# A change to a kernel

A Trainium2 kernel in raw Bass. Each change is traced through the code before it is run; then its result is given, and at the end why.

## The inputs

From the reference program:

~~~python
D_MODEL = 1024
BATCH = 1
SEQ = 256
DEPTH = 2
HEAD_DIM = 64
ROPE_DIM = HEAD_DIM // 4
ROPE_THETA = 500000.0
NORM_EPS = 1e-6
Q_BLOCK = 128
A_HEADS = D_MODEL // 128
A_WIDTH = A_HEADS * HEAD_DIM
A_PATTERNS = ((128, 1), (512, 4), (2048, 16))
B_WIDTH = D_MODEL - A_WIDTH
B_GROUP = 16
B_GROUPS = B_WIDTH // B_GROUP
B_STATE = 64
DT_MIN = 1e-3
DT_MAX = 1e-1
C_HEADS = D_MODEL // HEAD_DIM
C_NOPE = HEAD_DIM - ROPE_DIM
C_VDIM = HEAD_DIM
C_LATENT = D_MODEL // 4
IDX_HEADS = 8
IDX_DIM = 64
TOPK_MAX = 256
C_SPLITS = (C_HEADS * ROPE_DIM, C_HEADS * C_NOPE, C_LATENT, ROPE_DIM, IDX_HEADS * IDX_DIM, IDX_DIM)
C_IN = sum(C_SPLITS) + IDX_HEADS
FF_DENSE = ((8 * D_MODEL // 3 + 127) // 128) * 128
N_EXPERTS = 8
TOP_K_EXPERTS = 2
FF_EXPERT = 7 * D_MODEL // 2
kernel_name = 'hybrid_dilated_s5_dsa_moe_adaln'
~~~

The reference program's inputs, by name, type and shape:

~~~text
x: float32 [1, 256, 1024]
c: float32 [1, 1024]
w_ada: float32 [2, 1024, 6144]
b_ada: float32 [2, 6144]
g_mix: float32 [2, 1024]
g_ffn: float32 [2, 1024]
g_final: float32 [1024]
e_w_in: float32 [1, 1024, 2048]
e_w_out: float32 [1, 1024, 1024]
s5_a_re: float32 [1, 32, 64]
s5_a_im: float32 [1, 32, 64]
s5_log_dt: float32 [1, 32]
s5_b_re: float32 [1, 32, 64, 16]
s5_b_im: float32 [1, 32, 64, 16]
s5_c_re: float32 [1, 32, 16, 64]
s5_c_im: float32 [1, 32, 16, 64]
s5_d: float32 [1, 32, 16]
s5_w_glu: float32 [1, 512, 512]
s5_b_glu: float32 [1, 512]
ff_w_gate: float32 [1, 1024, 2816]
ff_w_up: float32 [1, 1024, 2816]
ff_w_down: float32 [1, 2816, 1024]
o_w_in: float32 [1, 1024, 1880]
o_w_out: float32 [1, 1024, 1024]
mla_g_kv: float32 [1, 256]
mla_w_uk: float32 [1, 256, 16, 48]
mla_w_uv: float32 [1, 256, 16, 64]
moe_w_router: float32 [1, 1024, 8]
moe_b_router: float32 [1, 8]
moe_w_gate: float32 [1, 8, 1024, 3584]
moe_w_up: float32 [1, 8, 1024, 3584]
moe_w_down: float32 [1, 8, 3584, 1024]
~~~

## The kernel

This version passes the check below. Parts that the changes do not touch are left out, as marked.

~~~python
import numpy as np
from contextlib import ExitStack
import concourse.bass as bass
from concourse import mybir
F32 = mybir.dt.float32
F32R = mybir.dt.float32r
U32 = mybir.dt.uint32
I32 = mybir.dt.int32
ALU = mybir.AluOpType
ACT = mybir.ActivationFunctionType
AX = mybir.AxisListType
P = 128
D = 1024
S = 256
NT = S // P
KD = D // P
# ... lines 17 to 30 left out
FF = 2816
FW = 512
FB = (FF + FW - 1) // FW
FL = FF - (FB - 1) * FW
# ... lines 35 to 40 left out
NCI = 4
NS0, NS1 = 5, 7
# ... lines 43 to 53 left out
C_ID, C_ONE, C_TRI = 0, P, 2 * P
# ... lines 55 to 96 left out
        self.eng, self.sem, self.n = eng, sem, 0
# ... lines 98 to 114 left out
def trunk(nc, A, out):
    ctx = ExitStack()
    with ctx:
        def sb(name, shape, dt=F32):
            return ctx.enter_context(nc.sbuf_tensor(name, shape, dt))
        def sem(name):
            return ctx.enter_context(nc.semaphore(name))
        cst = sb("cst", [P, NC])
        h = sb("h", [P, NT, D])
        gate_row = sb("gate_row", [P, 2, D])
        ring = sb("ring", [P, NS0, SLOT])
# ... lines 126 to 129 left out
        mod_b = sb("mod_b", [P, 2, KD])
# ... lines 131 to 141 left out
        y_rows = nc.dram_tensor("y_rows", (P + 2 * S, D), F32, kind="Internal").ap()
        hn_rows = nc.dram_tensor("hn_rows", (S, D), F32, kind="Internal").ap()
        AT_UT, AT_ADA, AT_WIDE, AT_WORK = 0, KD * S, KD * S + 6 * D, KD * S + 6 * D + 2 * SLOT
# ... lines 145 to 149 left out
        ada = at("ada", AT_ADA, [P, 6 * D])
        phase_buf = at("phase_buf", AT_WIDE, [P, 2, SLOT])
        work = at("work", AT_WORK, [P, WORK])
        ring_more = at("ring_more", AT_UT, [P, NS1 - NS0, SLOT])
        w_hi = at("w_hi", AT_WIDE, [P, NB, CHUNK], F32R)
        w_lo = at("w_lo", AT_WIDE + NB * CHUNK, [P, NB, CHUNK], F32R)
        ps = [ctx.enter_context(nc.psum_tensor(f"ps{i}", [P, 512], F32)) for i in range(8)]
        ident = cst[:, C_ID:C_ID + P]
# ... lines 158 to 182 left out
        hn = W0.take(NT, D)
        qk_tok = hn
# ... lines 185 to 192 left out
        WA = Region(ada, 6 * D)
# ... lines 194 to 228 left out
        x_in = sem("x_in")
# ... lines 230 to 234 left out
        bias_in = sem("bias_in")
        tables_in = sem("tables_in")
        dt_ready = sem("dt_ready")
        cs_ready = sem("cs_ready")
# ... lines 239 to 245 stand in the diff
        part_ready = sem("part_ready")
        gemv_steps, gemv_done = sem("gemv_steps"), sem("gemv_done")
        hi_ready, lo_ready, chunk_done = sem("hi_ready"), sem("lo_ready"), sem("chunk_done")
        dve_steps, act_steps, pool_steps = sem("dve_steps"), sem("act_steps"), sem("pool_steps")
        c_ready = sem("c_ready")
        mod_summed = sem("mod_summed")
        mod_ready = sem("mod_ready")
        gate_ready = sem("gate_ready")
        h_ready = sem("h_ready")
        rms_ready = sem("rms_ready")
        hn_ready = sem("hn_ready")
# ... lines 257 to 266 left out
        kn_ready = sem("kn_ready")
        v_ready = sem("v_ready")
        idxT_done = sem("idxT_done")
        idxT_ready = sem("idxT_ready")
# ... lines 271 to 277 stand in the diff
        member_ready = sem("member_ready")
        pos_done = sem("pos_done")
        sel_ready = sem("sel_ready")
        gather_done = sem("gather_done")
# ... lines 282 to 292 left out
        experts_done = sem("experts_done")
# ... lines 294 to 307 left out
        W1.take(2 * KD * S - NT * D)
        assert W1.at >= NT * D + 2 * KD * S
# ... lines 310 to 320 left out
        WA1 = Region(ada, 6 * D)
        qT1 = WA1.take(8, S)
        kT1 = WA1.take(8, S)
        v1 = WA1.take(NT, D)
# ... lines 325 to 328 left out
        W2 = Region(work, WORK, NT * D + 2 * KD * S)
# ... lines 330 to 334 left out
        W3 = Region(work, WORK, NT * D)
# ... lines 336 to 342 left out
        y_sb = W3.take(D)
        y_hi = at("y_hi", AT_WORK + W3.at, [P, D], F32R)
        y_lo = at("y_lo", AT_WORK + W3.at - D, [P, D], F32R)
        W3.take(D)
# ... lines 347 to 364 left out
        final_y = hn
# ... lines 366 to 368 left out
        fills = [0] * NS1
        users = {"weights": 0, "ada": 0, "gemv": 0, "split": 0}
        last = [None] * NS1
        def slot_ap(s):
            return ring[:, s, :] if s < NS0 else ring_more[:, s - NS0, :]
        def push(slot, pieces, user):
            before = last[slot]
            fills[slot] += 16 * len(pieces)
            chunks = users["split"]
            users[user] += NCI if user == "split" else 1
            last[slot] = (user, users[user])
            stream.append((slot, pieces, before))
            return slot, fills[slot], chunks
        def block_ap(slot, k, n):
            return slot_ap(slot)[:, 0:k * n].rearrange("p (k n) -> p k n", k=k)
        n_item = [0]
        def item(srcs, k, n, user):
            s = n_item[0] % NS0
# ... lines 387 to 390 left out
        def ada_item(layer, sec, half, user="ada"):
            a = sec * D + half * 512
            got = item(w_ada[layer, :, a:a + 512], KD, 512, user)
            ada_items.append((got, (layer * 6 + sec) * KD + half * 4))
# ... lines 395 to 397 left out
        for sec, half in HALVES[:4]:
# ... lines 399 to 402 left out
        for sec, half in HALVES[4:]:
            ada_item(0, sec, half)
        e_out = [item(A["e_w_out"][0, :, i * 512:(i + 1) * 512], KD, 512, "weights") for i in range(2)]
        def ff_pieces(kind, b, slot, n=FW):
            if kind in ("gate", "up"):
                return [(block_ap(slot, KD, n), kp(A["ff_w_" + kind][0])[:, :, bass.ds(b * FW, n)])]
            return [(block_ap(slot, n // P, D), kp(A["ff_w_down"][0, bass.ds(b * FW, n), :]))]
        FFK = ("gate", "down", "up")
        ff_slot = {k: (n_item[0] + j) % NS0 for k, j in (("gate", 0), ("up", 1), ("down", 3))}
# ... lines 412 to 422 left out
        for (sec, half), back in zip(HALVES1[2:8], (3, 1) * 3):
# ... lines 424 to 432 left out
        for k in FFK:
            fills[ff_slot[k]] += 16 * (FB - 1)
        users["split"] += CB * (FB - 1)
# ... lines 436 to 438 left out
        ff_last = ff_static(("down",), FB - 1, FL)
        NQI, NCK, NQ0, NQ1 = IH * HD, LAT + ROPE + HD + IH, 256 + 2 * NOPE, 7 * NOPE
        o_w_in = kp(A["o_w_in"][0])
        def o_item(n, *cols):
            s = n_item[0] % NS0
# ... lines 444 to 449 left out
        o_qi = o_item(NQI, (1296, NQI))
        o_ck = o_item(NCK, (1024, LAT + ROPE), (1808, HD + IH))
        o_q = [o_item(NQ0, (0, NQ0)), o_item(NQ1, (NQ0, NQ1)), o_item(NQ1, (NQ0 + NQ1, NQ1))]
        s = n_item[0] % NS0
# ... lines 454 to 458 left out
        for sec, half in HALVES1[8:]:
# ... lines 460 to 463 left out
        moe_order = [(n_item[0] + j) % NS0 for j in range(NS0)]
        moe_slot = lambda m: (moe_order + list(range(NS0, NS1)))[m % NS1]
# ... lines 466 to 468 left out
        for b in range(1, MB):
            moe_items += [("gate", b), ("up", b), ("down", b - 1)]
        moe_items += [("down", MB - 1)]
        NI = len(moe_items)
        assert NI % NS1 == 0
        PER = NI // NS1
        CE = NCI * NI
        moe_at = {it: i for i, it in enumerate(moe_items)}
        def ff_chunk_of(n):
            return lambda slot, c: (slot_ap(slot)[:, 2 * c * n:(2 * c + 2) * n], P)
        def ff_half_chunk(slot, c):
            return slot_ap(slot)[:, c * 512:(c + 1) * 512], P
        def moe_chunk(slot, c):
            return slot_ap(slot)[:, c * CHUNK:(c + 1) * CHUNK], P
        def y_slot_of(b):
            return slot_ap(moe_slot(NI - NS1))[:, b * D:(b + 1) * D]
        used = {"weights": weights_used, "ada": ada_done, "gemv": gemv_done, "split": lo_ready}
# ... lines 486 to 517 left out
        exp_ready = sem("exp_ready")
        rden_ready = sem("rden_ready")
        p_ready = sem("p_ready")
        pT_done = sem("pT_done")
# ... lines 522 to 534 stand in the diff
                slot, pieces, before = entry
                if before is not None:
                    sp.wait_ge(used[before[0]], before[1])
                for dst, src in pieces:
                    sp.dma_start(dst, src).then_inc(fill[slot], 16)
# ... lines 540 to 552 left out
            def ff_load(k, b, n=FW):
                pieces = ff_pieces("down", b - 1, ff_slot[k]) if k == "down" else ff_pieces(k, b, ff_slot[k], n)
                for dst, src in pieces:
                    sp.dma_start(dst, src).then_inc(fill[ff_slot[k]], 16)
# ... lines 557 to 559 left out
            mid_at = {(2 + i // 2, ("down", "up")[i % 2]): e for i, e in enumerate(static_mid)}
            for b in range(2, FB):
                for k in FFK:
                    sp.wait_ge(lo_ready, (b - 2) * CB + (ff_chunks1 + ff_chunk[k] + NCI))
                    ff_load(k, b, FW if b < FB - 1 else FL)
# ... lines 565 to 568 left out
            def moe_load(m, j, e):
                kind, b = moe_items[m]
                s = moe_slot(m)
                if kind == "down":
                    src = A["moe_w_down"][0, bass.ds(e, 1), b * 512 + j * 256:b * 512 + (j + 1) * 256, :]
                    dst = block_ap(s, 4, D)[:, 2 * j:2 * j + 2, :]
# ... lines 575 to 578 left out
            for m in range(NS0):
# ... lines 580 to 584 left out
            for m in range(NS0, NS1):
                for j in range(2):
                    moe_load(m, j, 0)
            def moe_wait(m, j, e):
                sp.wait_ge(lo_ready, e * CE + (moe_c0 + NCI * (m - NS1) + 2 * (j + 1)))
            with sp.Fori(0, E - 1) as e:
                for m in range(NS1, NI):
# ... lines 592 to 594 left out
                for m in range(NS1):
# ... lines 596 to 598 left out
            for m in range(NS1, NI):
# ... lines 600 to 602 left out
            m_back = NI - NS1
            y_slot = slot_ap(moe_slot(m_back)).rearrange("p (b d) -> p b d", d=D)
            moe_wait(m_back + NS1, 1, E - 1)
# ... lines 606 to 624 left out
        def _(pool):
# ... lines 626 to 689 left out
            pool.wait_ge(hn_ready, NT * 2)
# ... lines 691 to 694 left out
            pool.wait_ge(hn_ready, NT * 4)
            pool.dma_start(hn_rows.rearrange("(t p) d -> p t d", p=P), hn).then_inc(rows_stored, 16)
# ... lines 697 to 705 left out
            pool.wait_ge(h_ready, 12)
            pool.dma_start(gate_row[:, 0, :], A["g_final"].unsqueeze(0).broadcast_to([P, D])).then_inc(late_in, 16)
# ... lines 708 to 714 left out
        def _(pe):
            mm = nc.tensor.matmul
# ... lines 717 to 721 left out
            def mm3(o, xh, xl, wh, wl, start, stop):
                mm(o, xh, wh, start=start, stop=False)
                mm(o, xh, wl, start=False, stop=False)
                return mm(o, xl, wh, start=False, stop=stop)
            def tr(o, i):
                n = i.shape[0]
                return nc.tensor.transpose(o, i, ident[0:n, 0:n])
            def s5_transposes():
                pe.wait_ge(s5_pads, 8)
                for i, bank in enumerate((5, 6, 7, 4)):
                    if i == 3:
                        pe.wait_ge(mod_ready, 1)
                    pad = (b_pad, c_pad)[i // 2]
                    for t in range(4):
                        w = tr(ps[bank][:, t * P:(t + 1) * P], pad[:, i % 2, t, :])
                    w.then_inc(s5_padT, 1)
            def matvec(i, bank):
                (ap, got), row = ada_items[i]
                arrived(got)
                for k in range(KD):
                    j = 32 * (k % 4)
                    w = mm(ps[bank][j:j + 32, :], c_col[:, k:k + 1].broadcast_to([P, 32]), ap[:, k, :],
                           start=k < 4, stop=False, tile_position=(0, j))
                    if k == 0:
                        release(w)
                for q in range(4):
                    j = 32 * q
# ... lines 749 to 754 stand in the diff
                    w = mm(ps[bank][:, c + q:c + q + 1], part[:, q * P:(q + 1) * P], sel_col, start=True, stop=True)
                return w
            def gemv_columns(i, bank, c):
                row = ada_items[i][1]
                mm(ps[bank][:, c:c + 4], bias_rows[0:BROWS, :], ident[0:BROWS, row:row + 4], start=True, stop=False)
                for q in range(4):
                    w = mm(ps[bank][:, c + q:c + q + 1], parts1[:, i - 12, q * P:(q + 1) * P], ones[:, 0:1],
                           start=False, stop=q == 3)
                return w
            def gemv_gate(i, bank):
                pe.wait_ge(gemv_done, i - 11)
                row = ada_items[i][1]
                mm(ps[bank][:, :], ones, parts1[:, i - 12, :], start=True, stop=False)
                for q in range(4):
                    w = mm(ps[bank][:, q * P:(q + 1) * P], ident[0:BROWS, row + q:row + q + 1].broadcast_to([BROWS, P]),
                           bias_rows[0:BROWS, :], start=False, stop=q == 3)
                w.then_inc(mod_summed, 1)
            def gate_of(i, part, bank):
                pe.wait_ge(part_ready, i + 1)
                mm(ps[bank][:, :], sel_col.broadcast_to([P, P]), part, start=True, stop=True).then_inc(mod_summed, 1)
            def norm(n, t, base=0):
                pe.wait_ge(hn_ready, NT * n + t + 1)
                for k in range(KD):
                    w = tr(ps[base + 2 * t + k // 4][:, (k % 4) * P:(k % 4 + 1) * P], hn[:, t, k * P:(k + 1) * P])
                    if k % 4 == 3:
                        w.then_inc(hnT_done, 1)
            def norm_first():
                for t in range(NT):
                    pe.wait_ge(hn_ready, t + 1)
                    for k in range(KD):
                        c = (k % 2) * S + t * P
                        w = tr(ps[k // 2][:, c:c + P], hn[:, t, k * P:(k + 1) * P])
                        if t == NT - 1 and k % 2:
                            w.then_inc(hnT_done, 1)
            def arrived(got):
                pe.wait_ge(fill[got[0]], got[1])
            def scores_pair(n, qT_, kT_, pair, first=False):
                if not first:
                    pe.wait_ge(max_ready, n)
                for t in range(NT):
                    for i in range(2):
                        r = slice(HD * i, HD * i + HD)
                        w = mm(ps[i][:, KOFF[t]:KOFF[t] + KEYS[t]], qT_[r, pair, t * P:(t + 1) * P],
# ... lines 798 to 809 left out
            def weigh_pair(n, v, pair, cat0):
# ... lines 811 to 814 left out
                for cols, keys, tile_, first, last_ in ((slice(0, P), slice(0, P), 0, True, True),
                                                        (slice(P, S), slice(P, S), 0, True, False),
                                                        (slice(P, S), slice(S, KW), 1, False, True)):
                    for i in range(2):
                        hd = slice((2 * pair + i) * HD, (2 * pair + i + 1) * HD)
                        w = mm(o[HD * i:HD * i + HD, cols], v[:, tile_, hd], pT[:, (n + i) % 2, keys], start=first, stop=last_)
# ... lines 821 to 826 left out
            mm(ps[6][:, 0:G_S5], row_one, row_dt, start=True, stop=True).then_inc(dt_ready, 1)
# ... lines 828 to 839 left out
            columns_of(3, parts0[:, 3, :], 4, 12).then_inc(mod_summed, 1)
# ... lines 841 to 843 left out
            def s_proj(c):
# ... lines 845 to 847 left out
                for k in range(KD):
                    w = mm(ps[2 + c // 2][:, (c % 2) * S:(c % 2 + 1) * S], ap[:, k, c * P:(c + 1) * P], uT[:, k, :],
# ... lines 850 to 852 left out
            def qkv(s):
# ... lines 854 to 864 left out
                w = mm(ps[(0, 2, 0)[i] + t][:, :], uT[:, k, t * P:(t + 1) * P], ap[:, k, :], start=k == 0, stop=k == KD - 1)
# ... lines 866 to 870 left out
            def drive(j):
# ... lines 872 to 879 left out
                for i in range(2):
                    w = mm(ps[(6, 4, 5)[j % 3]][:, i * S:(i + 1) * S], s5_bT[r, i, j // 4, :], s_inT[r, j // 4, :], start=True,
# ... lines 882 to 928 left out
            def ada_step(i):
                part = parts_b[:, i % 2, :]
                if i < 4:
                    columns_of(4 + i, part, 7, 4 * i).then_inc(mod_summed, 1)
                else:
                    if i == 4:
                        pe.wait_ge(mod_ready, 2)
# ... lines 936 to 938 left out
            def glu():
# ... lines 940 to 942 left out
                for c in range(4):
                    for k in range(4):
                        w = mm(ps[6 + c // 2][:, (c % 2) * S:(c % 2 + 1) * S], ap[:, k, c * P:(c + 1) * P], s5_y[:, k, :],
# ... lines 946 to 966 left out
            def e_out_part(n, t, ks):
                ap, got = e_out[n]
                arrived(got)
                for k in ks:
                    w = mm(ps[2 * n + t][:, :], catT[:, k, t * P:(t + 1) * P], ap[:, k, :], start=k == 4, stop=k == 3)
# ... lines 972 to 989 left out
            norm(1, 0, 4)
            e_out_part(1, 1, (0, 1, 2, 3))
            pending[0] = 2
            def chunk_mm(q, c, outs, xh, xl, ks, rhs, n, first, final, signal=True):
                pe.wait_ge(lo_ready, q + 1)
# ... lines 995 to 998 left out
                w.then_inc(chunk_done, 1)
# ... lines 1000 to 1007 left out
            def rows_of(q, bank, n, t, norm_n):
                for c in range(NCI):
                    pe.wait_ge(lo_ready, q + c + 1)
                    if c % 2 == 0:
                        pe.wait_ge(x_ready, 4 * (norm_n - 1) + 2 * t + c // 2 + 1)
                    for j in range(2):
                        k = 2 * c + j
                        w = mm3(ps[bank][:, 0:n], xh(k, t), xl(k, t), halves(n)(w_hi, c, j), halves(n)(w_lo, c, j),
# ... lines 1016 to 1018 left out
                    if t == NT - 1:
                        w.then_inc(chunk_done, 1)
            def ff_T(u0, n=FW):
                for t in range(NT):
                    pe.wait_ge(mid_ready, u0 + t + 1)
                    for i in range(n // P):
                        w = tr(ps[2 + t][:, i * P:(i + 1) * P], mid[:, t, i * P:(i + 1) * P])
                    w.then_inc(midT_done, 1)
            def ff_down(q, u0, first):
                pe.wait_ge(midT_ready, u0 + 2)
                for c in range(NCI):
                    pe.wait_ge(lo_ready, q + c + 1)
                    for half in range(2):
                        a = half * 512
                        for t in range(NT):
                            w = mm3(ps[4 + 2 * t + half][:, :], mT_hi[:, t, c, :], mT_lo[:, t, c, :],
# ... lines 1035 to 1048 stand in the diff
                pe.wait_ge(silu_done, u0 + 2)
                rows(q, (0, 1), n, (0, 1))
                ff_T(u0)
                rows(q, (0, 1), n, (2, 3))
                ff_down(q + NCI, u0, first)
                rows(q + 2 * NCI, (2, 3), n, range(NCI))
            rows_of(ff_first["gate"][2], 0, FW, 0, 1)
            norm(1, 1, 4)
            rows_of(ff_first["gate"][2], 1, FW, 1, 1)
            rows(ff_first["up"][2], (2, 3), FW, range(NCI))
            ff_block(0, True)
            with pe.Fori(1, FB - 2) as i:
                ff_block(i, False)
# ... lines 1062 to 1082 stand in the diff
            pe.wait_ge(ckr_copied, 2)
            for t in range(NT):
                w = tr(ps[2][:, t * P:(t + 1) * P], k_iw[:, t, 0:2 * HD])
            w.then_inc(idxT_done, 1)
# ... lines 1087 to 1093 left out
            def logits(pr):
# ... lines 1095 to 1098 left out
                for t in range(NT):
                    for i in range(2):
                        r = slice(HD * i, HD * i + HD)
                        w = mm(ps[2 + i][:, KOFF[t]:KOFF[t] + KEYS[t]], qiT[r, pr, t * P:(t + 1) * P], kiT[r, 0:KEYS[t]],
# ... lines 1103 to 1124 left out
            for i in range(4):
                t, half = i // 2, i % 2
                for k in range(2):
                    w = mm(ps[4 + i][:, 0:384], ckvT[:, k, t * P:(t + 1) * P], uk_ap[:, k, half * 384:(half + 1) * 384],
# ... lines 1129 to 1133 left out
            for i in range(4):
                t, half = i // 2, i % 2
                for k in range(2):
                    w = mm(ps[i][:, :], ckvT[:, k, t * P:(t + 1) * P], uv_ap[:, k, half * 512:(half + 1) * 512],
# ... lines 1138 to 1155 left out
            def ada_step(i):
                part = parts2[:, i % 2, :]
                if i < 2:
                    columns_of(12 + i, part, 7, 4 * i).then_inc(mod_summed, 1)
                else:
                    if i == 2:
                        pe.wait_ge(mod_ready, 4)
# ... lines 1163 to 1180 left out
            pe.wait_ge(cat_ready, 12)
            def o_out_part(n, t):
                ap, got = o_out[n]
                arrived(got)
# ... lines 1185 to 1193 stand in the diff
                    w = mm(ps[4 + 2 * t][:, 0:E], uT[:, k, t * P:(t + 1) * P], w_r[:, k, :],
                           start=k == 0, stop=k == KD - 1)
                    release(w)
                return w
# ... lines 1198 to 1201 left out
            norm(3, 0)
# ... lines 1203 to 1206 left out
            keep_busy(9, 2)
            norm(3, 1)
            keep_busy(5, 0)
# ... lines 1210 to 1212 left out
            mm(ps[5][:, 0:E], tri, member(0), start=True, stop=True)
            mm(ps[5][:, E:2 * E], ones, member(0), start=True, stop=False)
            pe.wait_ge(member_ready, 2)
            mm(ps[5][:, E:2 * E], tri, member(1), start=False, stop=True).then_inc(pos_done, 1)
            mm(ps[4][:, 2 * E:3 * E], ones, member(0), start=True, stop=False)
            mm(ps[4][:, 2 * E:3 * E], ones, member(1), start=False, stop=True).then_inc(pos_done, 1)
            def gather(g, first=False):
                pe.wait_ge(sel_ready, g + 1)
                for bank in range(2):
                    for k in range(4):
                        o = ps[6 + bank][:, k * P:(k + 1) * P]
                        d = slice((4 * bank + k) * P, (4 * bank + k + 1) * P)
                        for t in range(NT):
                            w = mm(o, hn[:, t, d], sel[:, t, :], start=t == 0, stop=t == NT - 1)
                            if first and bank == 0 and k == 0 and t == 0:
# ... lines 1228 to 1232 left out
            def slot_tokens():
                for t in range(NT):
                    w = mm(ps[3][:, 0:3], sel[:, t, :], info[:, t, :], start=t == 0, stop=t == NT - 1)
# ... lines 1236 to 1238 left out
            UF = FB * NT
            def expert(job, g, gather_next, r=None):
# ... lines 1241 to 1244 left out
                def project(kind, b, bank):
                    for c in range(NCI):
                        if kind == "gate" and b == 0 and c % 2 == 0:
                            pe.wait_ge(e_ready, g * 2 + (c // 2 + 1))
                        chunk_mm(chunks(kind, b) + c, c, [ps[bank][:, :]], eh, el, (2 * c, 2 * c + 1), halves(512), 512,
# ... lines 1250 to 1255 left out
                def down(b, cs=range(NCI)):
                    pe.wait_ge(midT_ready, unit(b) + 1)
                    for c in cs:
                        pe.wait_ge(lo_ready, chunks("down", b) + (c + 1))
# ... lines 1260 to 1263 left out
                        w.then_inc(chunk_done, 1)
                for b in range(MB):
# ... lines 1266 to 1281 left out
                    if b and b < MB - 1:
                        down(b - 1)
# ... lines 1284 to 1287 left out
                    if b == 4 and gather_next:
                        pe.wait_ge(rows_gathered, g * 16 + 16)
                        for bank in range(2):
                            for k in range(4):
                                w = tr(ps[6 + bank][:, k * P:(k + 1) * P], x_e[:, 4 * bank + k, :])
                            w.then_inc(gather_done, 1)
                down(MB - 2, (0, 1))
                transposes(MB - 1)
                down(MB - 2, (2, 3))
                down(MB - 1)
            def scatter(t, banks):
                for half in range(2):
                    n = slice(half * 512, (half + 1) * 512)
                    mm(ps[banks[half]][:, :], selT[:, t * P:(t + 1) * P], y_hi[:, n], start=True, stop=False)
                    mm(ps[banks[half]][:, :], selT[:, t * P:(t + 1) * P], y_lo[:, n], start=False,
                       stop=True).then_inc(scatter_done, 1)
            keep_busy(3, 0)
            gather(0, True)
            keep_busy(8, 0)
# ... lines 1307 to 1324 left out
        def _(act):
# ... lines 1326 to 1331 left out
            act.dma_start(ident, A["consts"][:, C_ID:C_ID + P]).then_inc(ident_in, 16)
# ... lines 1333 to 1338 left out
            act.dma_start(h[:, :, :], x_tok).then_inc(x_in, 16)
# ... lines 1340 to 1371 left out
            def s5_weights():
                for i, (dst, scale) in enumerate(((s5_bT[:, 0], 1.0), (s5_bT[:, 1], 1.0), (s5_cT[:, 0], 1.0),
                                                  (s5_cT[:, 1], -1.0), (s5_cT[:, 2], -1.0))):
                    bank = ps[(5, 6, 7, 7, 4)[i]]
                    act.wait_ge(s5_padT, (1, 2, 3, 3, 4)[i])
                    fn(dst, bank[:, :].rearrange("p (t q) -> p t q", t=4), ACT.Copy, scale=scale).then_inc(s5_wT_ready, 1)
            def part_out(i, part, bank, summed=0):
                act.wait_ge(ada_done, i + 1)
                if summed:
                    act.wait_ge(mod_summed, summed)
                fn(part, ps[bank][:, :], ACT.Copy).then_inc(part_ready, 1)
            def gate_out(row, half, bank, summed):
                act.wait_ge(mod_summed, summed)
                fn(gate_row[:, row, half * 512:(half + 1) * 512], ps[bank][:, :], ACT.Copy).then_inc(gate_ready, 1)
            def rms(src, junk, width, t):
                step(fn(junk, src, ACT.Square, accum_out=stat[:, t:t + 1]))
                step.wait()
# ... lines 1389 to 1405 stand in the diff
                    act.wait_ge(hnT_done, k // 2 + 1)
                    fn(uT[:, k, :], ps[k // 2][:, (k % 2) * S:(k % 2 + 1) * S], ACT.Identity, scale=mod_a[:, 0, k:k + 1],
                       bias=mod_b[:, 0, k:k + 1]).then_inc(uT_ready, 1)
            def norm_out(n, t, base=0):
                m = n % 2
                act.wait_ge(mod_ready, n + 1)
                act.wait_ge(hnT_done, 4 * n + 2 * t + 1)
                for k in range(4):
                    fn(uT[:, k, t * P:(t + 1) * P], ps[base + 2 * t][:, k * P:(k + 1) * P], ACT.Identity,
                       scale=mod_a[:, m, k:k + 1], bias=mod_b[:, m, k:k + 1]).then_inc(uT_ready, 1)
            def norm_hi(n, t):
                norm_out(n, t, 4)
# ... lines 1418 to 1421 left out
            def high(q, c, src, n=P):
                if not isinstance(q, int) or q >= NB:
                    act.wait_ge(chunk_done, q + 1 - NB)
                w = w_hi[0:n, c, 0:src.free_size()]
                fn(w, src, ACT.Copy).then_inc(hi_ready, 1)
            def arrived(slot, value):
                act.wait_ge(fill[slot], value)
# ... lines 1429 to 1453 left out
            norm_stats(0)
# ... lines 1455 to 1473 left out
            for i, (dst, bank) in enumerate(((qT, 2), (qT, 3), (kT, 2), (kT, 3))):
                act.wait_ge(qkT_done, i + 1)
                fn(dst[:, 2 * (i % 2):2 * (i % 2) + 2, :], ps[bank][:, :].rearrange("p (c s) -> p c s", c=2),
# ... lines 1477 to 1481 left out
            th = lambda c: hn.rearrange("p t d -> p (t d)")[:, c * S:(c + 1) * S]
# ... lines 1483 to 1510 left out
            def item_high(q, slot, value, chunk, chunks=range(NCI)):
                arrived(slot, value)
                for c in chunks:
                    high(q + c, c, *chunk(slot, c))
            def moe_high(q, slot, value, chunks=range(NCI)):
                for c in chunks:
                    act.wait_ge(half_fill[slot][c // 2], value)
                    ap, n = moe_chunk(slot, c)
                    high(q + c, c, ap, n)
            def silus(u0, w=FW):
                for t in range(NT):
                    fn(mid[:, t, 0:w], ps[t][:, 0:w], ACT.Silu).then_inc(silu_done, 1)
            def midT_high(u0, w=FW):
                for t in range(NT):
                    act.wait_ge(midT_done, u0 + t + 1)
                    fn(mT_hi[:, t, 0:w // P, :], ps[2 + t][:, 0:w].rearrange("p (i t) -> p i t", t=P), ACT.Copy).then_inc(midT_hi_ready, 1)
            def ff_block(i, w=FW):
                q = i * CB + ff_chunks1
                v = lambda k: (ff_slot[k], i * 16 + (ff_fill1[k] + 16))
                item_high(q, *v("gate"), ff_chunk_of(w))
                midT_high(i * NT)
                item_high(q + NCI, *v("down"), moe_chunk)
                act.wait_ge(chunk_done, q + NCI)
                silus(i * NT + NT, w)
                item_high(q + 2 * NCI, *v("up"), ff_chunk_of(w))
            item_high(ff_first["gate"][2], *ff_first["gate"][:2], ff_chunk_of(FW))
            roots()
            for t in range(NT):
                act.wait_ge(h_ready, 2 * t + 2)
                rms(h[:, t, :], hn[:, t, :], D, t)
                norm_hi(1, t)
            item_high(ff_first["up"][2], *ff_first["up"][:2], ff_chunk_of(FW))
            act.wait_ge(chunk_done, NCI)
            silus(0)
# ... lines 1545 to 1554 stand in the diff
                item_high(q, slot, value, ff_chunk_of(n), chunks)
            def o_rows_done(it):
                act.wait_ge(chunk_done, it[1][2] + NCI)
            def relu(i):
                act.wait_ge(logit_done, i + 1)
                if i >= 2:
                    act.wait_ge(score_added, i - 1)
                fn(sm[:, i % 2, :], ps[2 + i % 2][:, 0:KW], ACT.Relu, scale=SC).then_inc(relu_ready, 1)
            def q_out(i, banks, a, h0, n):
# ... lines 1564 to 1571 stand in the diff
            o_rows_done(o_qi)
            for t in range(NT):
                fn(q_i[:, t, :, ROPE:], heads(ps[t][:, :], 8)[:, :, ROPE:], ACT.Copy).then_inc(qi_copied, 1)
            o_high(o_q[0])
# ... lines 1576 to 1580 left out
            for t in range(NT):
                rms(ckr[:, t, 0:LAT], flat_uT[:, 3 * KW + t * LAT:3 * KW + (t + 1) * LAT], LAT, t)
            o_high(o_q[1], (0, 1))
            q_out(0, (4, 5), 256, 0, 2)
            o_high(o_q[1], (2,))
# ... lines 1586 to 1588 left out
            o_high(o_q[1], (3,))
            o_high(o_q[2], (0,))
            relu(0)
            relu(1)
            o_high(o_q[2], (1, 2))
            relu(2)
            relu(3)
            o_high(o_q[2], (3,))
# ... lines 1597 to 1639 left out
            for t in range(NT):
                act.wait_ge(h_ready, 8 + 2 * t + 2)
                rms(h[:, t, :], hn[:, t, :], D, t)
                norm_out(3, t)
# ... lines 1644 to 1647 left out
            UF = FB * NT
            def slots_in(g, halves_=(0, 1)):
                for i in halves_:
                    act.wait_ge(gather_done, g * 2 + (i + 1))
                    for k in range(4 * i, 4 * i + 4):
                        w = fn(x_e[:, k, :], ps[6 + i][:, (k % 4) * P:(k % 4 + 1) * P], ACT.Identity, scale=mod_a[:, 1, k:k + 1],
                               bias=mod_b[:, 1, k:k + 1])
# ... lines 1655 to 1659 left out
            def expert(job, g, gather_next, gate_made=False, r=None):
                def convert(kind, b, cs=range(NCI)):
                    m = moe_at[kind, b]
                    moe_high(job * CE + (moe_c0 + NCI * m), moe_slot(m), job * (16 * PER) + 16 * (m // NS1 + 1), cs)
                def silu_of(b):
                    act.wait_ge(chunk_done, job * CE + (moe_c0 + NCI * (moe_at["gate", b] + 1)))
# ... lines 1666 to 1670 left out
                for b in range(MB):
# ... lines 1672 to 1685 left out
                    if b:
                        midT_high_of(b - 1)
                        convert("down", b - 1, (0, 1))
# ... lines 1689 to 1691 left out
                        convert("down", b - 1, (2, 3))
                convert("down", MB - 1, (0,))
                midT_high_of(MB - 1)
                convert("down", MB - 1, (1,))
                if gather_next:
                    act.wait_ge(chunk_done, job * CE + (moe_c0 + NCI * (moe_at["up", MB - 1] + 1)))
                    slots_high(g + 1)
                convert("down", MB - 1, (2, 3))
# ... lines 1700 to 1722 left out
            norm_stats(4)
        @block.vector
        def _(dve):
# ... lines 1726 to 1730 left out
                step.wait()
            V.memset(row_one, 1.0)
            V.memset(eps[:, :], EPS).then_inc(eps_ready, 1)
            def columns(i, layer, summed, bank):
# ... lines 1735 to 1742 stand in the diff
                dve.wait_ge(hi_ready, q + 1)
                f = src.free_size()
                V.tensor_tensor(w_lo[0:n, c, 0:f], src, w_hi[0:n, c, 0:f].bitcast(F32), ALU.subtract).then_inc(lo_ready, 1)
            def item_low(q, slot, chunk, chunks=range(NCI)):
                for c in chunks:
                    low(q + c, c, *chunk(slot, c))
# ... lines 1749 to 1751 left out
            def norm_scale(n, t, count):
                chained(rstd(t, count))
                V.tensor_scalar(hn[:, t, :], h[:, t, :], stat[:, 4 + t:5 + t], None, ALU.mult).then_inc(hn_ready, 1)
            def norm_first_out():
                for k in (2, 3, 6, 7):
                    dve.wait_ge(hnT_done, k // 2 + 1)
                    V.tensor_scalar(uT[:, k, :], ps[k // 2][:, (k % 2) * S:(k % 2 + 1) * S], mod_a[:, 0, k:k + 1],
                                    mod_b[:, 0, k:k + 1], ALU.mult, ALU.add).then_inc(uT_ready, 1)
            def norm_out(n, t, base=0):
                m = n % 2
                dve.wait_ge(hnT_done, 4 * n + 2 * t + 2)
                for k in range(4, KD):
                    V.tensor_scalar(uT[:, k, t * P:(t + 1) * P], ps[base + 2 * t + 1][:, (k - 4) * P:(k - 3) * P],
# ... lines 1765 to 1770 stand in the diff
                    V.tensor_tensor(x_lo[:, ks, ts], uT[:, ks, ts], x_hi[:, ks, ts].bitcast(F32), ALU.subtract).then_inc(x_ready, 1)
            def rope(dst, src, t, n, sem_):
                x1, x2 = src[:, :, 0:HALF], src[:, :, HALF:ROPE]
                a, b = rope_buf[:, 0, 0:n, :], rope_buf[:, 1, 0:n, :]
# ... lines 1775 to 1816 left out
            def residual(t, gates, m, banks, base=None):
                dve.wait_ge(gate_ready, gates)
                for n in range(2):
                    if base is not None:
                        dve.wait_ge(mix_out_done, base + 2 * t + n + 1)
                    y = ps[banks[n]][:, :]
                    chained(V.tensor_tensor(y, y, gate_row[:, m, n * 512:(n + 1) * 512], ALU.mult))
                    x = h[:, t, n * 512:(n + 1) * 512]
                    V.tensor_tensor(x, x, y, ALU.add).then_inc(h_ready, 1)
# ... lines 1826 to 1845 left out
            def level(n):
# ... lines 1847 to 1856 left out
                if n == NLEV - 1:
                    columns(0, 0, 1, 4)
                    dve.wait_ge(mod_ready, 1)
# ... lines 1860 to 1886 left out
            for t in range(NT):
                norm_scale(0, t, t + 1)
# ... lines 1889 to 1933 left out
            for pair in range(A_HEADS // 2):
# ... lines 1935 to 1940 left out
                for c in ((), (0, 1), (2, 3), ())[pair]:
                    t = hn.rearrange("p t d -> p (t d)")[:, c * S:(c + 1) * S]
# ... lines 1943 to 1948 left out
            item_low(ff_first["gate"][2], ff_first["gate"][0], ff_chunk_of(FW))
            for t in range(NT):
                residual(t, 4, 0, (t, 2 + t), 0)
                dve.wait_ge(h_ready, 2 * t + 2)
                norm_scale(1, t, 3 + t)
                dve.wait_ge(mod_ready, 2)
                norm_split(1, t)
            item_low(ff_first["up"][2], ff_first["up"][0], ff_chunk_of(FW))
            def mids(u0, q, w=FW):
                dve.wait_ge(chunk_done, q)
                for t in range(NT):
                    dve.wait_ge(silu_done, u0 + t + 1)
                    V.tensor_tensor(mid[:, t, 0:w], mid[:, t, 0:w], ps[2 + t][:, 0:w], ALU.mult).then_inc(mid_ready, 1)
            def midT_low(u0, w=FW):
                for t in range(NT):
                    dve.wait_ge(midT_hi_ready, u0 + t + 1)
                    V.tensor_tensor(mT_lo[:, t, 0:w // P, :], ps[2 + t][:, 0:w].rearrange("p (i t) -> p i t", t=P),
                                    mT_hi[:, t, 0:w // P, :].bitcast(F32), ALU.subtract).then_inc(midT_ready, 1)
            def gemv(i, k):
                (ap, got), _ = ada_items[i]
                acc = parts1[:, i - 12, :]
                if k == 0:
                    dve.wait_ge(fill[got[0]], got[1])
# ... lines 1972 to 1979 left out
            def ff_block(i, w=FW, gemvs=True):
                q = i * CB + ff_chunks1
                a = 12 + 2 * i
                def split(kind, c, *steps):
                    item_low(q + FFK.index(kind) * NCI, ff_slot[kind], moe_chunk if kind == "down" else ff_chunk_of(w), (c,))
# ... lines 1985 to 1993 left out
                for c in range(NCI):
                    split("down", c, (a, 4 + c))
                for c in range(NCI):
                    split("up", c, (a + 1, 2 * c), (a + 1, 2 * c + 1))
# ... lines 1998 to 2007 stand in the diff
            def k_index(t):
                kk = k_iw[:, t, :]
                a = LAT + ROPE
# ... lines 2011 to 2031 left out
            def add_score(i):
                dve.wait_ge(relu_ready, i + 1)
                dve.wait_ge(ki_ready, 2)
                for t in range(NT):
                    c = slice(KOFF[t], KOFF[t] + KEYS[t])
                    wi = k_iw[:, t, 2 * HD + i:2 * HD + i + 1]
                    if i == 0:
                        w = V.tensor_scalar(score[:, c], sm[:, 0, c], wi, None, ALU.mult)
                    else:
# ... lines 2041 to 2056 stand in the diff
            q_index(1)
            o_low(o_q[0], (1, 2, 3))
            dve.wait_ge(ckr_copied, 2)
            for t in range(NT):
                k_index(t)
            o_low(o_q[1], (0, 1))
# ... lines 2063 to 2065 left out
            o_low(o_q[1], (2,))
            dve.wait_ge(idxT_done, 1)
            V.tensor_copy(kiT[:, :], ps[2][:, 0:S]).then_inc(idxT_ready, 1)
            o_low(o_q[1], (3,))
            q_rope(0)
            o_low(o_q[2], (0,))
# ... lines 2072 to 2074 left out
            o_low(o_q[2], (1, 2))
            add_score(2)
            add_score(3)
            o_low(o_q[2], (3,))
# ... lines 2079 to 2094 left out
            for pair in range(C_HEADS // 2):
# ... lines 2096 to 2101 left out
                if pair == 3:
                    dve.wait_ge(mod_summed, 14)
                    V.scalar_tensor_tensor(mod_a[:, 1, :], ps[7][:, 0:KD], 1.0, g_col[:, 3, :], ALU.add,
                                           ALU.mult).then_inc(mod_ready, 1)
            for t in range(NT):
                residual(t, 6, 0, (4 + t, 6 + t), 4)
                dve.wait_ge(h_ready, 8 + 2 * t + 2)
                norm_scale(3, t, 9 + t)
                dve.wait_ge(mod_ready, 4)
                norm_out(3, t)
# ... lines 2112 to 2166 left out
            UF = FB * NT
# ... lines 2168 to 2191 left out
            def expert(job, e_next, g, gather_next, gate_made=False, r=None):
# ... lines 2193 to 2195 left out
                def mids_of(b):
                    dve.wait_ge(chunk_done, job * CE + (moe_c0 + NCI * (moe_at["up", b] + 1)))
                    dve.wait_ge(silu_done, job * MB + (UF + b + 1))
                    V.tensor_tensor(mid_e[:, :], mid_e[:, :], ps[1][:, :], ALU.mult).then_inc(mid_ready, 1)
                def midT_low_of(b):
                    dve.wait_ge(midT_hi_ready, job * MB + (UF + b + 1))
                    V.tensor_tensor(eT_lo[:, b % 2, :, :], ps[2][:, :].rearrange("p (i t) -> p i t", i=4),
                                    eT_hi[:, b % 2, :, :].bitcast(F32), ALU.subtract).then_inc(midT_ready, 1)
# ... lines 2204 to 2248 left out
            def y_out(job, half, to_rows, r=None):
                dve.wait_ge(chunk_done, job * CE + moe_c0)
# ... lines 2251 to 2259 left out
            def scattered(r, t, half, bank):
# ... lines 2261 to 2263 left out
                V.tensor_tensor(y, y, ps[bank][:, :], ALU.add).then_inc(scatter_added, 1)
# ... lines 2265 to 2292 left out
            for t in range(NT):
# ... lines 2294 to 2296 left out
                V.memset(stat[:, 31:32], 0.0).then_inc(experts_done, 1)
# ... lines 2298 to 2323 left out
~~~

## The check

Each version is built for the chip and then run in the instruction-level simulator with its race detector on. The run must end, and the outputs must be finite and agree with the reference within bounds. A version can fail by a data race, a semaphore race, a deadlock, NaN or inf, wrong values, a read of memory that it has not written, or a refusal by the build. The simulator fills memory that was never written with NaN and refuses most reads of bytes that still belong to an earlier tile.

## Change 1, to the kernel above

~~~diff
--- before.py
+++ after.py
@@ -239,7 +239,10 @@
         powers_ready = sem("powers_ready")
         f_ready = sem("f_ready")
         late_in = sem("late_in")
-        fill = [sem(f"slot{i}_filled") for i in range(NS1)]
+        down_rows = sem("down_rows")
+        shift_summed = sem("shift_summed")
+        shift_ready = sem("shift_ready")
+        fill = [sem(f"slot{i}_filled") for i in range(NS0)]
         half_fill = [[sem(f"slot{i}_half{j}_filled") for j in range(2)] for i in range(NS1)]
         weights_used = sem("weights_used")
         ada_done = sem("ada_done")
@@ -271,7 +274,6 @@
         logit_done = sem("logit_done")
         relu_ready = sem("relu_ready")
         score_added = sem("score_added")
-        mask_ready = sem("mask_ready")
         router_done = sem("router_done")
         gap_ready = sem("gap_ready")
         gap_exp = sem("gap_exp")
@@ -522,13 +524,10 @@
         pT_ready = sem("pT_ready")
         o_done = sem("o_done")
         cat_ready = sem("cat_ready")
-        gate_done = sem("gate_done")
         silu_done = sem("silu_done")
-        up_done = sem("up_done")
         mid_ready = sem("mid_ready")
         midT_done = sem("midT_done")
         midT_ready = sem("midT_ready")
-        down_done = sem("down_done")
         @block.sync
         def _(sp):
             def load(entry):
@@ -749,6 +748,9 @@
                     w = mm(ps[bank][j:j + 32, q * P:(q + 1) * P], ident[0:BROWS, row + q:row + q + 1].broadcast_to([BROWS, 32]),
                            bias_rows[0:BROWS, :], start=False, stop=True, tile_position=(0, j))
                 w.then_inc(ada_done, 1)
+            def keep_busy(n, bank):
+                for _ in range(n):
+                    mm(ps[bank][:, 0:P], ident, ident, start=True, stop=True)
             def columns_of(i, part, bank, c):
                 pe.wait_ge(part_ready, i + 1)
                 for q in range(4):
@@ -1035,14 +1037,17 @@
                                     w_hi[:, c, a:a + 512], w_lo[:, c, a:a + 512], first and c == 0, False)
                     w.then_inc(chunk_done, 1)
             def ff_down_last(q, u0):
-                pe.wait_ge(midT_ready, u0 + 2)
-                for c in range(NCI):
-                    i, half = c // 2, c % 2
-                    pe.wait_ge(lo_ready, q + c + 1)
-                    for t in range(NT):
+                for t in range(NT):
+                    pe.wait_ge(midT_ready, u0 + t + 1)
+                    for c in range(NCI):
+                        i, half = c // 2, c % 2
+                        pe.wait_ge(lo_ready, q + c + 1)
                         w = mm3(ps[4 + 2 * t + half][:, :], mT_hi[:, t, i, :], mT_lo[:, t, i, :],
                                 w_hi[:, c, 0:512], w_lo[:, c, 0:512], False, i == 1)
-                    w.then_inc(chunk_done, 1)
+                        if t == NT - 1:
+                            w.then_inc(chunk_done, 1)
+                    if t == 0:
+                        w.then_inc(down_rows, 1)
             def ff_block(i, first, n=FW):
                 q = i * CB + ff_chunks1
                 u0 = i * NT
@@ -1062,21 +1067,25 @@
             ff_block(FB - 2, False, FL)
             pe.wait_ge(silu_done, FB * NT)
             gemv_gate(16, 0)
+            ff_T((FB - 1) * NT, FL)
             gemv_gate(17, 1)
-            ff_T((FB - 1) * NT, FL)
             ff_down_last(ff_last["down"][2], (FB - 1) * NT)
             pe.wait_ge(gemv_done, 8)
-            for i in range(4):
-                gemv_columns(12 + i, 2, 4 * i)
+            gemv_columns(12, 2, 0)
+            gemv_columns(13, 2, 4)
+            keep_busy(6, 3)
+            gemv_columns(14, 2, 8)
+            gemv_columns(15, 2, 12).then_inc(mod_summed, 1)
+            norm(2, 0, 4)
             gemv_columns(18, 2, 16)
-            gemv_columns(19, 2, 20).then_inc(mod_summed, 1)
-            norm(2, 0, 4)
             norm(2, 1, 4)
+            keep_busy(4, 3)
+            gemv_columns(19, 2, 20).then_inc(shift_summed, 1)
             o_rows = lambda it, banks, chunks=range(NCI): rows(it[1][2], banks, it[0], chunks)
             pe.wait_ge(gate_ready, 6)
             for t in range(NT):
                 rows_of(o_qi[1][2], t, NQI, t, 2)
-            pe.wait_ge(mod_ready, 3)
+            pe.wait_ge(shift_ready, 1)
             o_rows(o_ck, (2, 3))
             o_rows(o_q[0], (4, 5))
             pe.wait_ge(ki_ready, 2)
@@ -1185,9 +1194,6 @@
                 for k in range(KD):
                     w = mm(ps[4 + 2 * n + t][:, :], ctxT[:, k, t * P:(t + 1) * P], ap[:, k, :], start=k == 0, stop=k == KD - 1)
                 w.then_inc(mix_out_done, 1)
-            def keep_busy(n, bank):
-                for _ in range(n):
-                    mm(ps[bank][:, 0:P], ident, ident, start=True, stop=True)
             def router(t):
                 pe.wait_ge(uT_ready, 40 + KD * (t + 1))
                 for k in range(KD):
@@ -1389,17 +1395,19 @@
                 fn(stat[:, 2 + t:3 + t], stat[:, t:t + 1], ACT.Sqrt, bias=eps[:, 0:1], scale=1.0 / width).then_inc(rms_ready, 1)
             def roots():
                 fn(stat[:, 30:31], eps[:, 0:1], ACT.Sqrt)
+            def norm_stat(n, t):
+                if n == 0:
+                    act.wait_ge(x_in, 16)
+                elif n < 4:
+                    act.wait_ge(h_ready, 4 * (n - 1) + 2 * t + 2)
+                else:
+                    act.wait_ge(experts_done, t + 1)
+                if n:
+                    act.wait_ge(hn_ready, NT * n - NT + t + 1)
+                rms(h[:, t, :], hn[:, t, :], D, t)
             def norm_stats(n):
                 for t in range(NT):
-                    if n == 0:
-                        act.wait_ge(x_in, 16)
-                    elif n < 4:
-                        act.wait_ge(h_ready, 4 * (n - 1) + 2 * t + 2)
-                    else:
-                        act.wait_ge(experts_done, t + 1)
-                    if n:
-                        act.wait_ge(hn_ready, NT * n - NT + t + 1)
-                    rms(h[:, t, :], hn[:, t, :], D, t)
+                    norm_stat(n, t)
             def norm_first_out():
                 act.wait_ge(mod_ready, 1)
                 for k in (0, 1, 4, 5):
@@ -1545,10 +1553,10 @@
             with act.Fori(0, FB - 2) as i:
                 ff_block(i)
             ff_block(FB - 2, FL)
+            item_high(ff_last["down"][2], *ff_last["down"][:2], ff_half_chunk)
             gate_out(0, 0, 0, 10)
+            midT_high((FB - 1) * NT, FL)
             gate_out(0, 1, 1, 11)
-            midT_high((FB - 1) * NT, FL)
-            item_high(ff_last["down"][2], *ff_last["down"][:2], ff_half_chunk)
             roots()
             def o_high(it, chunks=range(NCI)):
                 n, (slot, value, q) = it
@@ -1564,8 +1572,11 @@
                 o_rows_done(o_q[i])
                 for t in range(NT):
                     fn(q_tok[:, t, h0:h0 + n, ROPE:], heads(ps[banks[t]][:, a:a + n * NOPE], n), ACT.Copy).then_inc(q_copied, 1)
-            o_high(o_qi)
-            norm_stats(2)
+            o_high(o_qi, (0, 1))
+            norm_stat(2, 0)
+            o_high(o_qi, (2,))
+            norm_stat(2, 1)
+            o_high(o_qi, (3,))
             for t in range(NT):
                 norm_hi(2, t)
             o_high(o_ck)
@@ -1735,8 +1746,6 @@
                 dve.wait_ge(mod_summed, summed)
                 m = ps[bank][:, 0:2 * KD].rearrange("p (a k) -> p a k", a=2)
                 step(V.tensor_copy(mod_b[:, i, :], m[:, 0, :]))
-                if (i, layer) == (0, 1):
-                    step(V.tensor_copy(mod_b[:, 1, :], ps[bank][:, 2 * KD:3 * KD]))
                 V.scalar_tensor_tensor(mod_a[:, i, :], m[:, 1, :], 1.0, g_col[:, 2 * i + layer, :], ALU.add,
                                        ALU.mult).then_inc(mod_ready, 1)
             def low(q, c, src, n=P):
@@ -1765,6 +1774,8 @@
                                     mod_a[:, m, k:k + 1], mod_b[:, m, k:k + 1], ALU.mult, ALU.add).then_inc(uT_ready, 1)
             def norm_split(n, t):
                 norm_out(n, t, 4)
+                x_low(n, t)
+            def x_low(n, t):
                 for half in range(2):
                     dve.wait_ge(x_hi_ready, 4 * (n - 1) + 2 * t + half + 1)
                     ks, ts = slice(4 * half, 4 * half + 4), slice(t * P, (t + 1) * P)
@@ -1998,10 +2009,10 @@
             for i in range(FB - 2):
                 ff_block(i)
             ff_block(FB - 2, FL, False)
+            item_low(ff_last["down"][2], ff_last["down"][0], ff_half_chunk, (0, 1, 2))
             mids((FB - 1) * NT, ff_last["down"][2], FL)
+            item_low(ff_last["down"][2], ff_last["down"][0], ff_half_chunk, (3,))
             midT_low((FB - 1) * NT, FL)
-            item_low(ff_last["down"][2], ff_last["down"][0], ff_half_chunk)
-            dve.wait_ge(chunk_done, ff_last["down"][2] + NCI)
             def o_low(it, chunks=range(NCI)):
                 n, (slot, _, q) = it
                 item_low(q, slot, ff_chunk_of(n), chunks)
@@ -2041,16 +2052,26 @@
                         w = V.scalar_tensor_tensor(score[:, c], sm[:, i % 2, c], wi, score[:, c], ALU.mult, ALU.add)
                 w.then_inc(score_added, 1)
                 dve.wait_ge(score_added, i + 1)
-            o_low(o_qi)
-            for t in range(NT):
-                residual(t, 4, 1, (4 + 2 * t, 5 + 2 * t))
-            for t in range(NT):
-                dve.wait_ge(h_ready, 4 + 2 * t + 2)
-                norm_scale(2, t, 5 + t)
+            dve.wait_ge(down_rows, 1)
+            residual(0, 4, 1, (4, 5))
+            dve.wait_ge(chunk_done, ff_last["down"][2] + NCI)
+            residual(1, 4, 1, (6, 7))
+            dve.wait_ge(h_ready, 6)
+            norm_scale(2, 0, 5)
+            o_low(o_qi, (0,))
             columns(0, 1, 12, 2)
+            dve.wait_ge(h_ready, 8)
+            norm_scale(2, 1, 6)
             dve.wait_ge(mod_ready, 3)
-            for t in range(NT):
-                norm_split(2, t)
+            norm_out(2, 0, 4)
+            o_low(o_qi, (1,))
+            x_low(2, 0)
+            o_low(o_qi, (2,))
+            norm_out(2, 1, 4)
+            o_low(o_qi, (3,))
+            x_low(2, 1)
+            dve.wait_ge(shift_summed, 1)
+            V.tensor_copy(mod_b[:, 1, :], ps[2][:, 2 * KD:3 * KD]).then_inc(shift_ready, 1)
             o_low(o_ck)
             q_index(0)
             o_low(o_q[0], (0,))
~~~

### Trace

1. The hunks in order.
- Semaphores: adds `down_rows`, `shift_summed` and `shift_ready`; cuts `fill` from NS1=7 to NS0=5; drops `mask_ready`, `gate_done`, `up_done`, `down_done`.
- PE: `keep_busy` is defined earlier. `ff_down_last` becomes t-outer and increments `down_rows`. `ff_T` moves ahead of `gemv_gate(17, 1)`. The gemv columns into bank 2 are spread around `norm(2, ...)`, with filler in bank 3, and the `mod_ready` 3 wait becomes `shift_ready` 1.
- ACT: `norm_stat` is split out. `item_high` moves before `gate_out`, and `midT_high` moves between the gates. `o_high(o_qi)` is interleaved with the statistics.
- DVE: `columns` loses the `mod_b[:, 1]` copy. `x_low` is split out. The `item_low` calls move. Residual, scale, columns, norm_out and x_low are interleaved, and the shift copy comes last.

2. Can `fill[5]` be indexed? `item` and `o_item` take `n_item[0] % NS0`, `ff_slot` also does, and `moe_high` waits on `half_fill`. The printed uses stay below 5. Some push sites and the body of `moe_load` are left out. No printed line uses the four dropped semaphores; the rest cannot be seen.

3. `ff_down_last`, with FB=6 and u0=10. At t=0, PE waits `midT_ready` 11 and `lo_ready` up to q+4, and writes banks 4 and 5. At t=1 it writes 6 and 7, and `chunk_done` rises per chunk only there. Could ACT overwrite `w_hi` chunk 0 while t=0 or t=1 still reads it? `high` waits `chunk_done` q+1-NB, and that increment follows the t=1 use; matmuls complete in program order. The four chunks occupy separate c positions, so nothing is reused early.

4. Does chunk 3 arrive before PE needs it? DVE does lows 0 to 2, then `mids`, low 3, `midT_low`. ACT's `item_high` needs only the fills and the `chunk_done` of the up chunks, which PE raises before `ff_T`. ACT then waits `mod_summed` 10, raised by `gemv_gate(16, 0)`, which PE issues before `ff_T`. `ff_T` waits `mid_ready`, given by `mids`, which needs neither `gate_out` nor low 3. `gate_out(0, 1, 1, 11)` follows `midT_high`, and `gemv_gate(17, 1)` follows `ff_T`. No cycle. Bank 0 was released by the `silu_done` FB*NT=12 wait, and so was bank 1.

5. Residual 0: `dve.wait_ge(down_rows, 1)` covers banks 4 and 5, and PE is meanwhile in banks 6 and 7. Residual 1 waits `chunk_done` q+NCI. `h_ready` goes 4 to 6 to 8. ACT's `norm_stat(2, 0)` waits 4*1+0+2=6 and `hn_ready` 3; `norm_stat(2, 1)` waits 8 and 4. `rms_ready` then reaches 5 and 6, matching `norm_scale(2, 0, 5)` and `norm_scale(2, 1, 6)`. Counts agree.

6. Interleave from there: ACT does o_qi highs 0 and 1, stat 0, high 2, stat 1, high 3, `norm_hi`. DVE does scale 0, low 0, columns, scale 1, norm_out 0, low 1, x_low 0, low 2, norm_out 1, low 3, x_low 1. Low 0 and low 1 have their highs already. `norm_out(2, 0, 4)` waits `hnT_done` 10, from PE's `norm(2, 0, 4)`, which waits `hn_ready` 5. `x_low(2, 0)` needs ACT's `norm_hi(2, 0)`, behind `mod_ready` 3 and high 3, both available. `norm(2, 1, 4)` waits `hn_ready` 6. `rows_of` waits come after both norms on PE. No deadlock.

7. `keep_busy(6, 3)` writes bank 3 columns 0:128 with fp32 `ident`, a legal matmul. Does any reader of bank 3 remain? `midT_low` t=1 read it, and PE passed `midT_ready` u0+2 at t=1 of `ff_down_last`; ACT's read comes before, through `midT_hi_ready`. Later `o_rows(o_ck, (2, 3))` is PE after PE. Ordered.

8. Bank 2. Columns 0:16 are filled by items 12 to 15, and `gemv_columns(15, 2, 12).then_inc(mod_summed, 1)` gives 12. DVE's `columns(0, 1, 12, 2)` waits `mod_summed` 12 and reads `ps[2][:, 0:16]` in two instructions, the second of which raises `mod_ready` to 3. In the old order all six items preceded that increment, and PE wrote bank 2 again only behind `mod_ready` 3. Now PE runs `norm(2, 0, 4)`, then `gemv_columns(18, 2, 16)` into the same bank. Does anything hold item 18 until DVE's reads finish?

9. Waits on PE between the increment and item 18: only `pe.wait_ge(hn_ready, NT * n + t + 1)` = 5. `hn_ready` 5 is raised by `norm_scale(2, 0, 5)`, which DVE issues before `o_low(o_qi, (0,))` and before `columns`. So the wait proves only that an instruction earlier than the read is complete. `gemv_columns` itself contains no wait. After `hn_ready` 5, PE has eight transposes to banks 4 and 5, then item 18 on bank 2. DVE has one 1024-element subtraction (which also waits `hi_ready`), then the two reads of bank 2. Either may come first; they can coincide.

10. The columns differ (16:20 against 0:16), so are the accesses harmless? The Trainium skill's PSUM page says that two engines on the same bank and quadrant collide even at disjoint columns, a TensorE write against a VectorE read included, raising `PSUM_COLLISION`, and that the guard must be per bank and quadrant. Both accesses span all 128 partitions. This is an unordered bank conflict.

11. Item 19: PE first passes `norm(2, 1, 4)`, waiting `hn_ready` 6, raised by `norm_scale(2, 1, 6)` after `columns` on DVE. So 19 is ordered behind the reads; only item 18 is exposed. The values of columns 0:16 are complete; item 18's `start=True` clears bits and not data, so no arithmetic would change.

12. Shift copy: DVE waits `shift_summed` 1 and reads columns 16:24; PE meanwhile writes banks 0 and 1 and touches bank 2 again only after `shift_ready` 1. `mod_b[:, 1]` next serves norm 3, m=1, behind `mod_ready` 4, a later DVE increment. Norm 2 uses m=0, so the delay is safe. `mod_summed` stays 12 after this stretch, so the later wait for 14 keeps its count.

13. Weighing: semaphore counts, chunk reuse and the absence of cycles hold on the printed lines. The one fault is `gemv_columns(18, 2, 16)` against DVE's read in `columns(0, 1, 12, 2)` on bank 2, with no semaphore between them. The forecast is a PSUM bank conflict reported as a data race; the remaining doubt is whether the detector judges by bank or only by overlapping bytes.

Verdict before the run: it fails with a data race (chance of passing: 30 in 100).

### Result

The version failed with a data race.

~~~text
PsumBankConflict: PSUM bank conflict (core 0): DVE READ(ps2) and the earlier PE WRITE(ps2) both use PSUM bank 2, partitions 0-31, and nothing orders them: the earlier instruction is PE instruction #1467 and engine DVE is only synchronized with PE instructions through #1454.
Prior Instruction I-2553 :  PE Matmult out=[dt.float32@ps2_set+19:[[512, 128], [1, 1]]] in=[dt.float32@cst_set+128:[[2213, 128], [1, 1]], dt.float32@ada_50_set+3456:[[6144, 128], [1, 128]]] start_tensor_calc=False stop_tensor_calc=True tile_size=(128, 128) tile_position=(0, 0) 
Current Instruction I-8227 : DVE TensorCopy wait:S[mod_summed]>=12 out=[dt.float32@mod_b_set:[[16, 128], [1, 8]]] in=[dt.float32@ps2_set:[[512, 128], [1, 8]]]  update:S[dve_steps]++1
~~~

## Trying a fix

Steps 8 to 10 found it. PE #1467 writes `ps2_set+19`, column 16+3 of `gemv_columns(18, 2, 16)`; DVE's TensorCopy in `columns(0, 1, 12, 2)` reads the bank. A repair can order item 18 after both reads; `mod_ready` 3, raised by the second, supplies that.

~~~diff
--- before.py
+++ after.py
@@ -1078,4 +1078,5 @@
             gemv_columns(15, 2, 12).then_inc(mod_summed, 1)
             norm(2, 0, 4)
+            pe.wait_ge(mod_ready, 3)
             gemv_columns(18, 2, 16)
             norm(2, 1, 4)
~~~

`mod_ready` reaches 3 only at the second read in `columns`, so item 18 can no longer meet either read. DVE gets there needing `mod_summed` 12, the statistics of row block 0 and o_qi chunk 0, all independent of item 18 and `norm(2, 1, 4)`, so no cycle appears. The wait adds no increment, and later counts stay. The main risk is another conflict in the interleaved norm or shift copy that this first report hid. Chance of passing: 86 in 100.

The patched version passed the check.

The pass confirms that a PE wait for `mod_ready` 3 before item 18 ends the conflict; the patched version was not run on a chip. This is a cure. On PE it newly holds back only item 18, until `columns` is done: `norm(2, 1, 4)` was already held behind `columns` by `hn_ready` 6. The rest of the interleave stays, and the printed lines show no other place to mend.

## Why change 1 failed

The guard must be per bank and quadrant, as the Trainium skill's PSUM page says. Before the change, items 18 and 19 preceded the increment to 12, and PE wrote bank 2 again only behind `pe.wait_ge(mod_ready, 3)`.

A run on a chip could go wrong: by that page, reads that collide with a TensorE write mostly return wrong data. On a chip: not run.

The trace in hindsight. The forecast was right. Step 9 decided it: "the wait proves only that an instruction earlier than the read is complete". Step 10 supplied the bank rule, and both hold.

The phrase in step 11, "no arithmetic would change", holds for the cleared bits; by the PSUM page, a collision on a chip can still corrupt the read.

The result settles the doubt of step 13: the detector judges by bank, since column 19 and columns 0:8 share no bytes. The patched version, which keeps the interleave, shows in the simulator that the orders of steps 4 to 6 end and that five `fill` semaphores suffice. Step 2 rested on left-out lines, and step 3 on `NB`, whose value is not printed.

To carry over. When matmuls into a PSUM bank are moved past the increment that frees another engine's read of that bank, check that semaphores order those matmuls and the read, one way or the other; disjoint columns in the same quadrant do not help, and a wait on an instruction that comes before the read is not enough.
